# A change to a kernel

A Trainium2 kernel in raw Bass. Each change is traced through the code before it is run; then its result is given, and at the end why.

## The inputs

From the reference program:

~~~python
D_MODEL = 2048
BATCH = 1
SEQ = 256
DEPTH = 1
GRID_W = 64
CTX_LEN = 256
EPS = 1e-6
RWKV_HEADS = 16
RWKV_HEAD = 64
RWKV_DIM = RWKV_HEADS * RWKV_HEAD
DECAY_LORA = 96
AAA_LORA = 96
GATE_LORA = 256
N_DIR = 2
DECAY_SCALE = math.exp(-0.5)
LNX_EPS = 64e-5
MLA_HEADS = 16
Q_LORA = 512
KV_LORA = 512
QK_NOPE = 128
QK_ROPE = 64
V_HEAD = 128
ROPE_THETA = 10000.0
ATTN_SCALE = (QK_NOPE + QK_ROPE) ** -0.5
Q_BLOCK = 128
D_FF = 5632
CONV_W = 3
N_BRANCH = 2
RWKV_IN = 3 * RWKV_DIM + N_DIR * DECAY_LORA + N_DIR * AAA_LORA + GATE_LORA
MLA_IN = Q_LORA + KV_LORA + QK_ROPE
GATE_IN = N_BRANCH * D_MODEL
D_IN = RWKV_IN + MLA_IN + GATE_IN
RWKV_SPLITS = [RWKV_DIM, 2 * RWKV_DIM, 3 * RWKV_DIM,
               3 * RWKV_DIM + N_DIR * DECAY_LORA,
               3 * RWKV_DIM + N_DIR * (DECAY_LORA + AAA_LORA)]
DEPTH_2 = 2
D_MIX = D_MODEL
SSD_WIDTH = D_MIX // 2
SSD_HEAD_DIM = 64
SSD_HEADS = SSD_WIDTH // SSD_HEAD_DIM
SSD_GROUPS = 2
SSD_STATE = 128
SSD_CONV = 4
def setup_inputs(seed=0):
    out = dict(first_inputs(seed))
    for name, value in second_inputs(seed + 1).items():
        if name != "x":
            out[name + "_2"] = value
    return out
def setup_inputs(seed=0):
    import zlib
    import numpy as np
    out = dict(_drawn_inputs(seed))
    spreads = {}
    factors = {'norm_mix_pre': 4.386,
     'norm_mix_post': 7.419,
     'norm_ffn_pre': 6.316,
     'norm_ffn_post': 8.0,
     'rwkv_k_k': 6.653,
     'rwkv_k_a': 5.606,
     'rwkv_lnx_w': 8.0,
     'rwkv_lnx_b': 7.663,
     'mla_q_norm': 8.0,
     'mla_kv_norm': 8.0,
     'gate_b': 8.0,
     'ffn_conv_b': 8.0,
     'norm_w_2': 3.899,
     'ssd_conv_b_2': 4.838,
     'ssd_norm_w_2': 6.78,
     'cfm_conv_b_2': 8.0,
     'cfm_ln_w_2': 8.0,
     'cfm_ln_b_2': 8.0,
     'att_q_norm_w_2': 8.0,
     'att_k_norm_w_2': 8.0,
     'att_lambda_q1_2': 8.0,
     'att_lambda_k1_2': 8.0,
     'att_lambda_q2_2': 5.026,
     'att_lambda_k2_2': 3.764,
     'att_subln_w_2': 8.0,
     'ssd_d_2': 64.0}
    for name, (base, spread) in spreads.items():
        noise = np.random.default_rng([zlib.crc32(name.encode()), seed]).standard_normal(out[name].shape)
        drawn = base * np.exp(spread * noise) if base else spread * noise
        out[name] = __import__('jax').numpy.asarray(drawn.astype(out[name].dtype))
    for name, factor in factors.items():
        out[name] = (out[name] * factor).astype(out[name].dtype)
    return out
~~~

## The kernel

This version passes the check below. Parts that the changes do not touch are left out, as marked.

~~~python
import math
from contextlib import ExitStack, contextmanager
import numpy as np
import concourse.bass as bass
from concourse import mybir
F32 = mybir.dt.float32
ACT = mybir.ActivationFunctionType
ALU = mybir.AluOpType
AX = mybir.AxisListType.X
P = 128
T = 256
D = 2048
DC = D // P
EPS = 1e-6
R_DIM, R_HEADS, R_HEAD = 1024, 16, 64
RC = R_DIM // P
DLORA, GLORA = 96, 256
DECAY_SCALE = math.exp(-0.5)
# ... lines 19 to 72 left out
def _pack_front(a):
# ... lines 74 to 78 left out
    first = _tiles(w[:, R_DIM:R_DIM + 512])
# ... lines 80 to 112 left out
def _pack_columns_2(a, l):
# ... lines 114 to 125 left out
    for n, _ in COLS_2:
        if n == 'lam':
            cols.append(lam)
        elif n == 'dt_b':
            cols.append(wide(a['ssd_dt_bias_2'][l]))
        elif n == 'a_log':
            cols.append(wide(a['ssd_a_log_2'][l]))
        else:
# ... lines 134 to 140 stand in the diff
    i = np.arange(P)
    c = {}
    c['ident'] = np.eye(P)
    c['ones'] = np.ones((P, P))
    c['halves'] = (i[:, None] // 64 == i[None, :] // 64).astype(float)
# ... lines 146 to 154 left out
    t = np.arange(T)
    f = (np.float32(10000.0) ** (-np.arange(0, 32, 2, dtype=np.float32) / np.float32(32))).astype(np.float32)
# ... lines 157 to 160 left out
    f2 = (1.0 / (np.float32(10000.0) ** (np.arange(0, 64, 2, dtype=np.float32) / np.float32(64)))).astype(np.float32)
    ang = t[None, :].astype(np.float32) * f2[i % 32][:, None]
    c['cos_att'], c['sin_att'] = np.cos(ang), np.sin(ang)
    c['upto'] = np.stack([(i[:, None] + P * s <= t[None, :]).astype(float) for s in range(2)], 1)
    fwd = np.stack([i[:, None] < i[None, :], i[:, None] <= i[None, :]], 1)
# ... lines 166 to 172 stand in the diff
    future = np.where(i[:, None] >= i[None, :], 0.0, -1e30)
    c['future3'] = np.concatenate([future, np.zeros((P, P)), future], 1)
    return np.concatenate([np.asarray(c[n], np.float32).reshape(P, -1) for n, _ in CONSTS], 1)
class Line:
    def __init__(self, sem):
# ... lines 178 to 197 left out
        before = {}
# ... lines 199 to 210 left out
def build_program(nc, A, out):
    ctx = ExitStack()
    with ctx:
# ... lines 214 to 220 left out
        arena = ctx.enter_context(nc.sbuf_tensor("arena", [P, ARENA], F32))
        ps = ctx.enter_context(nc.psum_tensor("ps", [P, 8, 512], F32))
        A = {**A, **{k: nc.dram_tensor(k, [P, DC * T], F32, kind="Internal").ap() for k in ("keep_h", "keep_o")},
             'keep_v': nc.dram_tensor("keep_v", [P, RC * T], F32, kind="Internal").ap(),
             **{k: nc.dram_tensor(k, [64, 1024], F32, kind="Internal").ap() for k in ("pack", "pack_y", "pack_t")}}
        V, S, G, M = nc.vector, nc.scalar, nc.gpsimd, nc.tensor
        def line(name):
            return Line(ctx.enter_context(nc.semaphore(name)))
        def view(off, *dims):
            n = int(np.prod(dims))
            assert off + n <= ARENA, (off, dims)
            v = arena[:, off:off + n]
            if len(dims) == 1:
                return v
            names = "abcde"[:len(dims)]
            return v.rearrange(f"p ({' '.join(names)}) -> p {' '.join(names)}",
                               **{x: d for x, d in zip(names, dims)})
        def C(name, *dims):
            at, n = CON[name]
            v = con[:, at:at + n]
            if len(dims) < 2:
                return v
            names = "abcde"[:len(dims)]
            return v.rearrange(f"p ({' '.join(names)}) -> p {' '.join(names)}",
                               **{x: d for x, d in zip(names, dims)})
# ... lines 246 to 252 left out
        dve_step, act_step, pool_step = line("dve_step"), line("act_step"), line("pool_step")
# ... lines 254 to 260 left out
        def stream_weights(sp):
            def load(n, s):
                sp.dma_start(ring[:, s].rearrange("p k n -> p (k n)"),
                                               A['weights'][n, :, :] if isinstance(n, int) else
                                               A['weights'][bass.ds(n, 1), :, :].rearrange("a p n -> p (a n)"))\
                    .then_inc(filled[s].sem, filled[s].up(sp, 16))
            def loads(first, n):
                with turns(sp, n // SLOTS, {slot_left: SLOTS, **{f: 16 for f in filled}}) as i:
                    for s in range(SLOTS):
                        sp.wait_ge(slot_left.sem, slot_left.due(sp))
# ... lines 271 to 273 left out
            sp.wait_ge(slot_left.sem, slot_left.due(sp))
            for n in range(SLOTS, ADA_TILES):
                sp.wait_ge(slot_left.sem, slot_left.due(sp))
# ... lines 277 to 331 left out
        def rms(X, chunks, width, feats, sq, rstd, bank=0):
            step = max(1, chunks // 4)
            def act(a, squares=True, root=True):
                for c in range(0, chunks if squares else 0, step):
                    S.activation(sq[:, c:c + step], X[:, c:c + step], ACT.Square).then_inc(squared.sem, squared.up(a))
# ... lines 337 to 457 left out
        def front_act(a):
# ... lines 459 to 463 left out
            def row(g):
                a.wait_ge(row_mm.sem, g + 1)
                S.copy(rows[:, g % 2], ps[:, 7, :]).then_inc(row_ready.sem, 1)
# ... lines 467 to 483 left out
        def front_dve(v):
# ... lines 485 to 495 left out
            def scale(j):
# ... lines 497 to 523 left out
        def shift(eng, step, X, parts, segs, mu, tmp):
# ... lines 525 to 528 left out
            E.tensor_tensor(tmp[:, :, 1:T - 1], X[:, :, 0:T - 2], X[:, :, 2:T], ALU.add)\
                .then_inc(step.sem, step.up(eng))
            E.tensor_copy(tmp[:, :, 0:1], X[:, :, 1:2]).then_inc(step.sem, step.up(eng))
            E.tensor_copy(tmp[:, :, T - 1:T], X[:, :, T - 2:T - 1]).then_inc(step.sem, step.up(eng))
            eng.wait_ge(step.sem, step.now(eng))
            E.tensor_scalar(tmp, tmp, 0.5, None, ALU.mult).then_inc(step.sem, step.up(eng))
            eng.wait_ge(step.sem, step.now(eng))
            E.tensor_tensor(tmp, tmp, X, ALU.subtract).then_inc(step.sem, step.up(eng))
            eng.wait_ge(step.sem, step.now(eng))
            t2 = tmp.rearrange("p (c s) t -> p c (s t)", s=n)
            E.tensor_tensor(t2, t2, mu.unsqueeze(2).to_broadcast([parts, mu.shape[1], n * T]), ALU.mult)\
                .then_inc(step.sem, step.up(eng))
            eng.wait_ge(step.sem, step.now(eng))
            E.tensor_tensor(X, X, tmp, ALU.add).then_inc(step.sem, step.up(eng))
            eng.wait_ge(step.sem, step.now(eng))
# ... lines 544 to 558 left out
        def late_sums(v, first, last):
            for n in range(first, last):
                s, b, kt = n % LATE_SLOTS, n // 4, n % 4
                v.wait_ge(late_in[s].sem, late_in[s].due(v, 16))
                for k in range(WK):
                    c = csil[:, kt * WK + k, 1:2]
                    if kt == 0 and k == 0:
                        ins = V.tensor_scalar(part[:, b], late[:, s, k], c, None, ALU.mult)
                    else:
                        v.wait_ge(late_summed.sem, late_summed.now(v))
                        ins = V.scalar_tensor_tensor(part[:, b], late[:, s, k], c, part[:, b], ALU.mult, ALU.add)
                    ins.then_inc(late_summed.sem, late_summed.up(v))
# ... lines 571 to 593 left out
        def win_act(a):
            def evict(dst, src):
                a.wait_ge(win.full[0].sem, win.full[0].due(a))
                S.copy(dst, src).then_inc(win.free[0].sem, win.free[0].up(a))
# ... lines 598 to 607 left out
            S.copy(cq[:], ps[:, 0:4, 0:T]).then_inc(act_step.sem, act_step.up(a))
# ... lines 609 to 673 left out
        def latents_dve(v):
# ... lines 675 to 682 left out
            V.tensor_tensor(kr, ps[:, 2, 0:T], C('sin_mla'), ALU.mult).then_inc(dve_step.sem, dve_step.up(v))
# ... lines 684 to 711 left out
        def mla_pe(p):
            slot_of = {}
            def unit(g, u):
# ... lines 715 to 726 left out
                first = u in ("qr", "qn0", "kn0", "v0")
# ... lines 728 to 826 left out
        def mla_act(a):
            rw_loads(a)
            def unit_copy(g, u):
                a.wait_ge(unit_mm.sem, unit_made(g, u))
                S.copy(unit_into(g, u), ps[:, unit_bank(u), :]).then_inc(unit_act.sem, 1)
            def exps(g, h):
                b0 = score_banks(g, h)
                a.wait_ge(s_max.sem, 4 * g + h + 1)
                for qt in range(2):
                    ins = S.activation(pr[:, h % 2, qt], ps[:, b0 + qt, :], ACT.Exp,
                                       bias=mx[:, h % 2, 2 + qt:3 + qt], scale=ATTN_SCALE,
                                       accum_out=mx[:, h % 2, 4 + qt:5 + qt])
                ins.then_inc(s_exp.sem, 1)
# ... lines 840 to 924 left out
        HF = 4
        JOBS = 8
        y_acc, k_acc = view(0, RC, T), view(2048, RC, T)
        upw = view(4096, 2, 2, R_DIM)
        RB = 20992
        scratch = ring[:].rearrange("p s k n -> p (s k n)")
        AR = scratch[:, 0:4096].rearrange("p (b c l t) -> p b c l t", b=2, c=HF, l=2)
        PX = scratch[:, 4096:8192].rearrange("p (b x h t) -> p b x h t", b=2, x=2, h=8)
        BT, KT, tC = view(RB, 2, HF, T), view(RB + 2048, 2, HF, T), view(RB + 4096, HF, T)
        tok = view(RB + 5120, 2, 2, 512)
        MR = view(RB + 7168, 2, 8, 2, P)
        TR = view(RB + 11264, 2, 8, P)
        Gv = view(RB + 13312, 2, 512)
        U0, U = view(RB + 14336, 2, 512), view(RB + 15360, 2, 512)
# ... lines 939 to 945 stand in the diff
        fm, fr = view(RB + 21760, 2, 2, HF), view(RB + 21776, 2, 2, HF)
        ksq = view(RB + 7168, RC, 2 * T)
        kk_of = [view(0, RC, T), kv[:, 0:RC, 0:T]]
        one_less = small[:, 0:RC]
        L = {n: line(f"rw_{n}") for n in (
            "w_mm a_mm tri_mm p_mm t_mm mr_mm tr_mm g_mm z5_mm x5_mm z6_mm fin_mm u0_mm u_mm s_mm sr_mm y_mm "
            "sig_in a_in dec_in kd_in ab_ready kt_ready r_ready p_in pk_out pk_in subst yt_in y_out unpacked "
            "tok_in mr_in tr_in g_in z5_in x5_in z6_in fin_in zero5 zero6 u0_in u_in s_in sr_in y_in "
            "v_mm v_in sq_in ss_mm root_in inv_in kkb_mm kk_in ones_in").split()}
        ev = {n: x.sem for n, x in L.items()}
# ... lines 956 to 960 left out
        def direction(n, x):
            return x if n // 2 % 2 == 0 else 1 - x
# ... lines 963 to 980 left out
        def rw_sp(sp):
            scr, scr_y, scr_t = A['pack'], A['pack_y'], A['pack_t']
            blocks = lambda m, x, b: m[x * 32 + b * 8:x * 32 + b * 8 + 8, :].rearrange("h (r s) -> r h s", r=32)
            for n in range(JOBS):
                px = PX[:, n % 2]
                sp.wait_ge(ev['p_in'], 2 * n + 2)
                for x in range(2):
                    for b in range(4):
                        o = 32 * b
                        sp.dma_start(blocks(scr, x, b), px[o:o + 32, x, :, o:o + 32]).then_inc(ev['pk_out'], 16)
# ... lines 991 to 1003 stand in the diff
                    for b in range(d, 3 + d):
                        o, at = 32 * b, 32 * (b % 2)
                        sp.dma_start(Yx[o:o + 32, x, :, at:at + 32], blocks(other, x, b)).then_inc(ev['unpacked'], 16)
            sp.wait_ge(ring_free.sem, 1)
        def rw_pe(p):
            vtok = lambda n, x, h: kv[:, RC + n % 2 * HF + h % 4,
                                      n // 4 * T + x * P + h // 4 * 64:n // 4 * T + x * P + h // 4 * 64 + 64]
            def values():
                p.wait_ge(rw_zero.sem, 3)
                for g in range(8):
# ... lines 1014 to 1016 left out
                    for c in range(2):
                        for t in range(2):
                            at = g // 4 * T + t * P
                            mm = M.transpose(ps[:, bank, (2 * c + t) * P:(2 * c + t + 1) * P],
                                             kv[:, RC + g % 4 * 2 + c, at:at + P], C('ident'))
                    mm.then_inc(ev['v_mm'], 1)
            def key_sums():
                for c in range(RC):
                    p.wait_ge(ev['sq_in'], c + 1)
                    mm = M.matmul(ps[64:80, 0, :], C('heads')[:, c * 16:(c + 1) * 16], ksq[:, c],
# ... lines 1027 to 1034 left out
            def decay_loras(n):
                s, hf, q, i, b = job(n)
                for x in range(2):
                    at = q * T + x * P
                    mm = M.matmul(ps[:, x, :], wa[0:DLORA + 1, direction(n, x), at:at + P],
                                  upw[0:DLORA + 1, 0, direction(n, x), hf * 512:hf * 512 + 512], start=True, stop=True)
                mm.then_inc(ev['w_mm'], 1)
            def rate_loras(n):
                s, hf, q, i, b = job(n)
                for c in range(HF):
                    for x in range(2):
                        at, d, f = q * T + x * P, direction(n, x), (hf * HF + c) * P
                        mm = M.matmul(ps[:, 2 + c // 2, c % 2 * T + x * P:c % 2 * T + x * P + P],
                                      upw[0:DLORA + 1, 1, d, f:f + P], wa[0:DLORA + 1, 2 + d, at:at + P],
                                      start=True, stop=True)
                mm.then_inc(ev['a_mm'], 1)
            def cumulate(n):
                p.wait_ge(ev['sig_in'], n + 1)
# ... lines 1053 to 1061 stand in the diff
                p.wait_ge(ev['ab_ready'], n + 1)
                for x in range(2):
                    t = slice(x * P, x * P + P)
                    for c in range(HF):
                        for e in (0, 64):
                            rows, lane = BT[e:e + 64, b, c, t], AR[e:e + 64, b, c, 0, t]
                            lhs, rhs = (rows, lane) if direction(n, x) == 0 else (lane, rows)
                            mm = M.matmul(ps[:, 4 + 2 * x + e // 64, c * P:(c + 1) * P], lhs, rhs, start=True, stop=True)
                    mm.then_inc(ev['p_mm'], 1)
            def turn_over(n):
                p.wait_ge(ev['p_in'], 2 * n + 2)
                p.wait_ge(ev['kt_ready'], n + 1)
                for k, src in enumerate((BT, KT)):
# ... lines 1075 to 1078 left out
                    for x in range(2):
                        for c in range(HF):
                            mm = M.transpose(ps[:, 6 - 2 * k + x, c * P:(c + 1) * P],
                                             src[:, n % 2, c, x * P:x * P + P], C('ident'))
                        mm.then_inc(ev['t_mm'], 1)
            def key_products(n):
                b, emit = n % 2, n >= 4
                if n == 0:
                    p.wait_ge(ev['kk_in'], 1)
                if 1 <= n <= 6:
                    p.wait_ge(ev['s_in'], 2 * n)
                if n - 1 >= 4:
                    p.wait_ge(ev['y_in'], 2 * (n - 1 - 4) + 2)
# ... lines 1092 to 1125 left out
            def key_values(n):
                emit = n >= 4
                for x in range(2):
                    p.wait_ge(ev['mr_in'], mr_count(n, 4 if emit else x + 1))
# ... lines 1130 to 1134 left out
            def merge_32_first(n):
                p.wait_ge(ev['p_in'], min(2 * n + 4, 2 * JOBS))
# ... lines 1137 to 1182 left out
            def state_values(n, x):
# ... lines 1184 to 1189 left out
                for c in range(HF):
                    for e in (0, 64):
                        mm = M.matmul(ps[:, 2 * x + e // 64, c * 64:(c + 1) * 64], AR[e:e + 64, b, c, 0, t],
                                      st[e:e + 64, hf * HF + c], start=True, stop=True)
                mm.then_inc(ev['u0_mm'], 1)
            def state_reads(n, x):
# ... lines 1196 to 1198 left out
                if n + 1 < JOBS:
# ... lines 1200 to 1202 left out
                t, st = slice(x * P, x * P + P), St[:, direction(n, x)]
                for c in range(HF):
                    for e in (0, 64):
                        mm = M.matmul(ps[e:e + 64, 4 + x, c * P:(c + 1) * P], st[e:e + 64, hf * HF + c],
                                      AR[e:e + 64, b, c, 1, t], start=True, stop=True)
                mm.then_inc(ev['sr_mm'], 1)
            def chain(n):
                s, hf, q, i, b = job(n)
                emit = q == 1
# ... lines 1212 to 1214 left out
                for x in range(2):
                    p.wait_ge(ev['u0_in'], 2 * n + x + 1)
                    for h in range(8):
                        o = slice(h * 64, (h + 1) * 64)
                        mm = M.matmul(ps[:, 6 + x, o], px[:, x, h], U0[:, x, o], start=True, stop=True)
# ... lines 1220 to 1225 stand in the diff
                            o = ps[64 * e:64 * e + 64, x, c * 64:(c + 1) * 64]
                            M.matmul(o, tok[:, 1, x, at], vtok(n, x, h), start=True, stop=False)
# ... lines 1228 to 1233 stand in the diff
                                h = 4 * e + c
                                o = ps[64 * e:64 * e + 64, 2 + x, c * P:(c + 1) * P]
                                M.matmul(o, vtok(n, x, h), MR[:, x, h, 1], start=True, stop=False)
# ... lines 1237 to 1247 stand in the diff
            key_sums()
            p.wait_ge(ev['root_in'], 1)
            p.wait_ge(ev['v_in'], 8)
            p.wait_ge(ev['ones_in'], 1)
            loras(0)
            cumulate(0)
            p.wait_ge(ev['a_in'], 1)
            key_norms(0, 0)
            p.wait_ge(ev['dec_in'], 1)
            own_products(0)
            for n in range(JOBS):
                more = n + 1 < JOBS
                if n == 3:
                    key_norms(1, 2)
# ... lines 1262 to 1269 stand in the diff
                key_products(n)
                if n >= 4:
                    rate_products(n)
                if more:
                    p.wait_ge(ev['dec_in'], n + 2)
# ... lines 1275 to 1277 left out
                    own_products(n + 1)
                state_values(n, 0)
                state_reads(n, 0)
                merge_32_first(n)
# ... lines 1282 to 1287 stand in the diff
        def rw_act(a):
            def key_squares():
                for c in range(RC):
# ... lines 1291 to 1318 stand in the diff
                a.wait_ge(ev['a_in'], n + 1)
                for c in range(HF):
                    f = hf * HF + c
                    ins = S.activation(KT[:, b, c], BT[:, b, c], ACT.Identity, scale=K('k_a', f),
                                       bias=one_less[:, f:f + 1])
                ins.then_inc(ev['kd_in'], 1)
            def turned(n):
                for k in range(2):
                    for x in range(2):
                        a.wait_ge(ev['t_mm'], 4 * n + 2 * k + x + 1)
                        S.copy(tok[:, k, x], ps[:, 6 - 2 * k + x, :]).then_inc(ev['tok_in'], 1)
            def key_values(n):
                for x in range(2):
                    a.wait_ge(ev['g_mm'], 2 * n + x + 1)
# ... lines 1333 to 1339 stand in the diff
                a.wait_ge(ev['z5_mm'], n + 1)
                w5 = ps[:, 6, :].rearrange("p (x h t) -> p x h t", x=2, h=8)
                S.copy(W5[32:64], w5[32:64])
                S.copy(W5[96:128], w5[96:128]).then_inc(ev['z5_in'], 1)
                a.wait_ge(ev['x5_mm'], n + 1)
                x5 = ps[:, 7, :].rearrange("p (x h t) -> p x h t", x=2, h=8)
                for x in range(2):
                    if direction(n, x) == 0:
                        S.copy(px[0:32, x, :, 32:64], x5[0:32, x])
                        S.copy(Yx[32:64, x, :, 0:32], x5[32:64, x])
                        ins = S.copy(px[64:96, x, :, 96:128], x5[64:96, x])
                    else:
                        S.copy(px[32:64, x, :, 0:32], x5[32:64, x])
                        S.copy(Yx[64:96, x, :, 32:64], x5[64:96, x])
                        ins = S.copy(px[96:128, x, :, 64:96], x5[96:128, x])
                ins.then_inc(ev['x5_in'], 1)
                reads_copy(n, 1)
                for x in range(2):
                    a.wait_ge(ev['z6_mm'], 2 * n + x + 1)
                    S.copy(W6[64:128, x], ps[64:128, 6 + x, :].rearrange("p (h t) -> p h t", h=8))\
                        .then_inc(ev['z6_in'], 1)
                for x in range(2):
                    a.wait_ge(ev['fin_mm'], 2 * n + x + 1)
                    src = ps[:, 6 + x, :].rearrange("p (h t) -> p h t", h=8)
                    if direction(n, x) == 0:
                        ins = S.copy(px[0:64, x, :, 64:128], src[0:64])
                    else:
                        ins = S.copy(px[64:128, x, :, 0:64], src[64:128])
                    ins.then_inc(ev['fin_in'], 1)
            def reads_copy(n, x):
                s, hf, q, i, b = job(n)
                if q == 1 and i == 0:
                    a.wait_ge(ev['sr_mm'], 2 * (n - 4) + x + 1)
                    S.copy(y_acc[:, hf * HF:hf * HF + HF, x * P:(x + 1) * P],
# ... lines 1374 to 1390 stand in the diff
                    key_rates(n + 1)
                key_values(n)
                merges(n)
                chain(n)
        def rw_pool(g):
            def reads(n):
                s, hf, q, i, b = job(n)
                g.wait_ge(ev['dec_in'], n + 1)
                G.tensor_tensor(AR[:, b, :, 1], AR[:, b, :, 1], rr[:, hf * HF:hf * HF + HF], ALU.mult)\
                    .then_inc(ev['r_ready'], 1)
                g.wait_ge(ev['r_ready'], n - 3)
            def clear(n):
                px = PX[:, n % 2]
                x = 0 if direction(n, 0) == 1 else 1
# ... lines 1405 to 1414 left out
            for n in range(-1, JOBS):
                if n + 2 < JOBS and n + 2 >= 4:
                    reads(n + 2)
                if n + 1 < JOBS:
                    clear(n + 1)
        def rw_dve(v):
            def step(ins):
                ins.then_inc(dve_step.sem, dve_step.up(v))
                v.wait_ge(dve_step.sem, dve_step.now(v))
# ... lines 1424 to 1435 left out
            def own_keys(q, b0):
                v.wait_ge(ev['kkb_mm'], q + 1)
                for c in range(RC):
                    ins = V.scalar_tensor_tensor(kk_of[q][:, c], kv[:, c, q * T:(q + 1) * T], K('k_k', c),
                                                 ps[:, b0 + c // 2, c % 2 * T:(c % 2 + 1) * T], ALU.mult, ALU.mult)
                ins.then_inc(ev['kk_in'], 1)
                v.wait_ge(ev['kk_in'], q + 1)
            def own_factors(n):
# ... lines 1444 to 1451 left out
                V.tensor_tensor(bt, bt, tC, ALU.mult).then_inc(ev['ab_ready'], 1)
            def key_factors(n):
# ... lines 1454 to 1456 left out
                if q == 0:
                    step(V.tensor_tensor(kt, kt, k, ALU.mult))
                    V.tensor_tensor(kt, kt, tC, ALU.mult).then_inc(dve_step.sem, dve_step.up(v))
                elif i == 0:
                    step(V.tensor_tensor(k_acc[:, f], kt, k, ALU.mult))
                    V.tensor_tensor(kt, k_acc[:, f], tC, ALU.mult).then_inc(dve_step.sem, dve_step.up(v))
                else:
                    step(V.tensor_tensor(kt, kt, k, ALU.mult))
                    step(V.tensor_tensor(k_acc[:, f], k_acc[:, f], kt, ALU.add))
                    V.tensor_tensor(kt, kt, tC, ALU.mult).then_inc(dve_step.sem, dve_step.up(v))
# ... lines 1467 to 1473 left out
            def own_products(n):
                for x in range(2):
                    v.wait_ge(ev['p_mm'], 2 * n + x + 1)
                    V.tensor_tensor(PX[:, n % 2, x], ps[:, 4 + 2 * x:6 + 2 * x, :].rearrange("p b (c t) -> p (b c) t", c=4),
                                    over(C('causal', 2, 2, P)[:, 0, 0], 8, P), ALU.mult).then_inc(ev['p_in'], 1)
            def key_products(n):
                emit = n >= 4
                mask = C('causal', 2, 2 * P)
                for x in range(2):
                    d = direction(n, x)
                    if not emit:
# ... lines 1485 to 1494 left out
            def rate_masks(n):
                mask = C('causal', 2, 2 * P)
                for x in range(2 if n >= 4 else 0):
                    v.wait_ge(ev['tr_mm'], 2 * (n - 4) + x + 1)
                    V.tensor_tensor(TR[:, x], ps[:, 2 * x:2 * x + 2, :].rearrange("p b (c t) -> p (b c) t", c=4),
                                    over(mask[:, direction(n, x), P:2 * P], 8, P), ALU.mult).then_inc(ev['tr_in'], 1)
# ... lines 1501 to 1516 stand in the diff
                        ins.then_inc(ev['subst'], 1)
            def first_values(n):
                for x in range(2):
                    v.wait_ge(ev['u0_mm'], 2 * n + x + 1)
                    if x == 0:
                        v.wait_ge(ev['g_in'], 2 * n + 2)
                    V.tensor_tensor(U0[:, x].rearrange("p (b t) -> p b t", b=2), ps[:, 2 * x:2 * x + 2, 0:256],
                                    Gv[:, x].rearrange("p (b t) -> p b t", b=2), ALU.add).then_inc(ev['u0_in'], 1)
            def states(n):
                s, hf, q, i, b = job(n)
                for x in range(2):
                    st = St[:, direction(n, x), hf * HF:hf * HF + HF]
                    v.wait_ge(ev['s_mm'], 2 * n + x + 1)
                    step(V.tensor_tensor(st, st, ps[:, x, 0:256].rearrange("p (c t) -> p c t", c=HF), ALU.add))
                    V.tensor_tensor(st, st, spread(fr[:, b, x], HF, 64), ALU.mult).then_inc(ev['s_in'], 1)
                v.wait_ge(ev['s_in'], 2 * n + 2)
            def outputs(n):
                s, hf, q, i, b = job(n)
                for x in range(2):
                    y = y_acc[:, hf * HF:hf * HF + HF, x * P:(x + 1) * P]
                    bank = lambda k: ps[:, k, :].rearrange("p (c t) -> p c t", c=HF)
# ... lines 1538 to 1542 left out
                    V.tensor_tensor(y, y, bank(2 + x), ALU.add).then_inc(ev['y_in'], 1)
                v.wait_ge(ev['y_in'], 2 * (n - 4) + 2)
# ... lines 1545 to 1617 left out
        def post_dve(v):
# ... lines 1619 to 1636 left out
            for c in range(RC):
                ins = V.tensor_scalar(yc[:, c], yc[:, c], K('lnx_w', c), K('lnx_b', c), ALU.mult, ALU.add)
                ins.then_inc(dve_step.sem, dve_step.up(v))
# ... lines 1640 to 1669 left out
        def drain(eng, copy, half, n_turns, dst):
# ... lines 1671 to 1687 left out
        def merge_act(a):
# ... lines 1689 to 1691 left out
            drain(a, S.copy, 0, 2, yb)
            drain(a, S.copy, 0, 2, yb[:, DC:])
# ... lines 1694 to 1696 left out
            with turns(a, 4, {**bg.per(), gate_in: 2, gate_used: 2}) as i:
                for h in range(2):
                    a.wait_ge(bg.full[h].sem, bg.full[h].due(a))
                    a.wait_ge(gate_used.sem, gate_used.due(a))
                    for s in range(4):
                        ins = S.activation(gt[:, h, s], ps[:, 4 * h + s, 0:T], ACT.Sigmoid,
                                           bias=K('gate_b', 0, 2 * DC)[:, bass.ds(i * 8 + (4 * h + s), 1)])
                        if s == 3:
                            ins.then_inc(gate_in.sem, gate_in.up(a))
# ... lines 1706 to 1733 left out
        def wait(eng, name, n=1):
# ... lines 1735 to 1739 left out
        def out_pe(p, ktiles, moving, before, second=None, squares=4):
# ... lines 1741 to 1798 left out
        def wout_act(a):
# ... lines 1800 to 1802 left out
            for k in range(DC):
                ins = S.activation(hs[:, k, 0:T], xT[:, k], ACT.Copy, scale=cx2[:, k:k + 1])
            ins.then_inc(nb["xs"].sem, nb["xs"].up(a))
# ... lines 1806 to 1845 left out
        def ffn_act(a):
# ... lines 1847 to 1849 left out
            with turns(a, FB, {conv_ready: 1, gelu_ready: 1}) as i:
                a.wait_ge(conv_ready.sem, conv_ready.due(a))
                for s in range(4):
                    ins = S.activation(ge[:, s], cv[:, s], ACT.Gelu_apprx_tanh,
                                       bias=K('conv_b', 0, FC)[:, bass.ds(i * 4 + s, 1)])
                ins.then_inc(gelu_ready.sem, gelu_ready.up(a))
# ... lines 1856 to 1937 left out
        def norm2_act(a, l):
# ... lines 1939 to 1941 left out
            for g in range(4):
                wait(a, "scaled")
                for c in range(4 * g, 4 * g + 4):
                    ins = S.activation(hB[:, c], hB[:, c], ACT.Copy, scale=K2(l, 'norm', c))
                ins.then_inc(nb["hb"].sem, nb["hb"].up(a))
# ... lines 1947 to 1960 left out
        def mix_pe(p, l):
            block = lambda n, extra=None: column_block(p, mb, n % 2, 4, lambda kc: hB[:, kc, :], extra=extra)
            second = lambda bank: ps[:, bank, T:2 * T]
            def cumulative():
                p.wait_ge(N['z_in'].sem, N['z_in'].due(p))
                p.wait_ge(N['a_in'].sem, N['a_in'].due(p))
# ... lines 1967 to 1972 left out
            def sums(bank, src):
# ... lines 1974 to 2023 left out
        def mix_act(a, l):
# ... lines 2025 to 2027 left out
            def drain_block(half, dst, extra=()):
# ... lines 2029 to 2031 left out
                S.copy(dst, ps[:, 4 * half:4 * half + 4, 0:T]).then_inc(act_step.sem, act_step.up(a))
# ... lines 2033 to 2044 left out
            S.activation(adt[:], adt[:], ACT.Exp, scale=-1.0).then_inc(act_step.sem, act_step.up(a))
            a.wait_ge(act_step.sem, act_step.now(a))
            S.activation(ea, K2(l, 'a_log', 0, 16), ACT.Exp).then_inc(N['ea'].sem, N['ea'].up(a))
# ... lines 2048 to 2078 left out
            S.copy(vT[:], ps[:, 2:4, :]).then_inc(act_step.sem, act_step.up(a))
# ... lines 2080 to 2082 left out
        def cfm_taps(eng, step, E, l, chunks):
            for c in chunks:
                E.tensor_scalar(cc[:, c], cu[:, c], K2(l, 'c_conv_w', 4 * (CFM_K - 1) + c),
                                               K2(l, 'c_conv_b', c), ALU.mult, ALU.add)\
                    .then_inc(step.sem, step.up(eng))
                eng.wait_ge(step.sem, step.now(eng))
            for j in range(1, CFM_K):
                for c in chunks:
                    if E is G:
                        E.tensor_scalar(ctap[:, j:T], cu[:, c, 0:T - j],
                                                       K2(l, 'c_conv_w', 4 * (CFM_K - 1 - j) + c), None, ALU.mult)\
                            .then_inc(step.sem, step.up(eng))
                        eng.wait_ge(step.sem, step.now(eng))
                        E.tensor_tensor(cc[:, c, j:T], cc[:, c, j:T], ctap[:, j:T], ALU.add)\
                            .then_inc(step.sem, step.up(eng))
                        eng.wait_ge(step.sem, step.now(eng))
                        continue
                    E.scalar_tensor_tensor(cc[:, c, j:T], cu[:, c, 0:T - j],
                                                          K2(l, 'c_conv_w', 4 * (CFM_K - 1 - j) + c), cc[:, c, j:T],
                                                          ALU.mult, ALU.add)\
                        .then_inc(step.sem, step.up(eng))
                    eng.wait_ge(step.sem, step.now(eng))
# ... lines 2105 to 2111 left out
        def mix_dve(v, l):
# ... lines 2113 to 2131 left out
            V.scalar_tensor_tensor(av[:], dtv[:], -1.0, over(ea, 2, S_HEADS), ALU.mult, ALU.mult)\
                .then_inc(N['a_in'].sem, N['a_in'].up(v))
            v.wait_ge(N['a_in'].sem, N['a_in'].now(v))
# ... lines 2135 to 2137 left out
            for n, c in enumerate(XORD):
# ... lines 2139 to 2145 left out
                for j in range(1, 4):
                    ins = V.scalar_tensor_tensor(dst[:, j:T], src[:, 0:T - j], K2(l, 's_conv_w', 12 * (3 - j) + c),
                                                 dst[:, j:T], ALU.mult, ALU.add)
                    ready = N['conv'] if j == 3 else dve_step
                    ins.then_inc(ready.sem, ready.up(v))
# ... lines 2151 to 2176 left out
            for half in range(2):
# ... lines 2178 to 2180 left out
                V.tensor_tensor(m, m, over(C('sin_att'), 4, T), ALU.mult).then_inc(dve_step.sem, dve_step.up(v))
                V.tensor_tensor(x, x, over(C('cos_att'), 4, T), ALU.mult).then_inc(dve_step.sem, dve_step.up(v))
# ... lines 2183 to 2196 left out
                V.tensor_tensor(cbm[:, g, 0:T], ps[:, 4 + g, 0:T], C('upto', 2, T)[:, 0], ALU.mult)\
                    .then_inc(dve_step.sem, dve_step.up(v))
                V.tensor_tensor(cbm[:, g, T:T + P], ps[:, 4 + g, T:T + P], C('upto', 2, T)[:, 1, P:T], ALU.mult)\
# ... lines 2200 to 2203 left out
        def ssd_pe(p):
            def sums(h):
# ... lines 2206 to 2226 left out
        def ssd_act(a):
            for h in range(S_HEADS):
                a.wait_ge(N['diff'].sem, N['diff'].due(a))
                S.activation(dd[:, h % 2], dd[:, h % 2], ACT.Exp).then_inc(N['dec'].sem, N['dec'].up(a))
            a.wait_ge(N['y_out'].sem, N['y_out'].due(a))
            rms_s[1](a, root=False)
        def ssd_dve(v, l):
# ... lines 2234 to 2266 left out
            v.sem_inc(N['y_out'].sem, N['y_out'].up(v))
# ... lines 2268 to 2270 left out
        def att_pe(p):
# ... lines 2272 to 2295 left out
            p.wait_ge(N['y_out'].sem, N['y_out'].due(p))
# ... lines 2297 to 2320 left out
        def att_act(a):
            def exps(h):
                a.wait_ge(at['s_max'].sem, at['s_max'].due(a))
                b = h % 2
                for c in range(2):
                    for qt, (lo, hi) in enumerate(((0, P), (P, P + T))):
                        n = 2 * c + qt
                        ins = S.activation(sa[:, b, c, lo:hi], sa[:, b, c, lo:hi], ACT.Exp,
                                           bias=small[:, 16 * b + 4 + n:16 * b + 5 + n], scale=1.0 / 8,
                                           accum_out=small[:, 16 * b + 8 + n:16 * b + 9 + n])
                ins.then_inc(at['s_exp'].sem, at['s_exp'].up(a))
            def turn(h):
                a.wait_ge(at['t_mm'].sem, at['t_mm'].due(a))
                S.copy(wT[:, h % 2], ps[:, 4 + h % 2, 0:384]).then_inc(at['t_in'].sem, at['t_in'].up(a))
# ... lines 2335 to 2345 left out
        def att_dve(v, l):
# ... lines 2347 to 2371 left out
            def mix(h):
# ... lines 2373 to 2380 left out
                for qt, (lo, hi) in enumerate(((0, P), (P, P + T))):
# ... lines 2382 to 2385 left out
                    ins = V.scalar_tensor_tensor(wt[:, b, lo:hi], sa[:, b, 0, lo:hi], r[:, qt:qt + 1],
                                                 sa[:, b, 1, lo:hi], ALU.mult, ALU.subtract)
                    ready = at['w_in'] if qt else dve_step
                    ins.then_inc(ready.sem, ready.up(v))
# ... lines 2390 to 2529 left out
def _inputs(a):
    a = {k: np.asarray(v) for k, v in a.items()}
    fm = lambda x: x.reshape(T, DC, P).transpose(2, 1, 0).reshape(P, DC * T)
# ... lines 2533 to 2558 left out
~~~

## The check

Each version is built for the chip and then run in the instruction-level simulator with its race detector on. The run must end, and the outputs must be finite and agree with the reference within bounds. A version can fail by a data race, a semaphore race, a deadlock, NaN or inf, wrong values, a read of memory that it has not written, or a refusal by the build. The simulator fills memory that was never written with NaN and refuses most reads of bytes that still belong to an earlier tile. The race detector takes semaphore waits and drains, with what follows from them, as order. Queue order serves between TensorE's matmuls and transposes, except in the row-tile case below; on another engine it does not order a compute instruction's write after an earlier compute instruction's read, whatever the distance. It also counts as data races, when nothing orders them, two engines on one PSUM bank and 32-partition quadrant, reads included; two matmuls from different row tiles of one tiling mode into one bank and quadrant; and two Pool instructions in which different Q7 cores both read or both write the same 16 partitions, the cores being counted from each operand's start partition. A wait on an engine's compute instruction covers its earlier compute instructions. Most reads of SBUF or PSUM bytes last written under another tensor's name are refused, padding included.

## Change 1, to the kernel above

~~~diff
--- before.py
+++ after.py
@@ -134,7 +134,7 @@
             cols.append(_columns(np.asarray(parts[n]).reshape(-1)))
     return np.concatenate(cols, 1)
 CONSTS = [('ident', P), ('ones', P), ('halves', P), ('rot_mla', P), ('rot_att', P), ('cos_mla', T), ('sin_mla', T),
-          ('cos_att', T), ('sin_att', T), ('upto', 2 * T), ('causal', 2 * 2 * P), ('tri', 2 * 2 * P),
+          ('cos_att', T), ('sin_att', T), ('upto', 2 * T), ('causal', 2 * 2 * P), ('sums', 2 * (P + 1)),
           ('heads', 8 * 16), ('fold', 2), ('future3', 3 * P)]
 CON, N_CON = _places(CONSTS)
 def _constants():
@@ -166,7 +166,8 @@
     bwd = np.stack([i[:, None] > i[None, :], i[:, None] >= i[None, :]], 1)
     c['causal'] = np.stack([fwd, bwd], 1)
     to_mid = np.stack([i <= 63, i >= 63], 1).astype(float)
-    c['tri'] = c['causal'] - to_mid[:, :, None, None]
+    j = np.arange(P + 1)[None, :]
+    c['sums'] = np.stack([i[:, None] < j, i[:, None] >= j], 1) - to_mid[:, :, None]
     head = lambda n: 2 * n + i // 64
     c['heads'] = np.stack([head(n)[:, None] == np.arange(16)[None, :] for n in range(8)], 1)
     c['fold'] = i[:, None] % 32 == np.arange(2)[None, :]
@@ -939,7 +940,7 @@
         W6, W5 = view(RB + 20480, 2, 8, 64), view(RB + 15360, 2, 8, 32)
         St = view(RB + 16384, 2, RC, 64)
         Yx = view(RB + 17408, 2, 8, 64)
-        pk, Yk, YTk = (view(RB + 18432 + 1024 * n, 32, 32)[0:64] for n in range(3))
+        pk, YTk = (view(RB + 18432 + 2048 * n, 32, 32)[0:64] for n in range(2))
         ptmp = view(RB + 21504, 256)[0:64]
         headT = view(RB + 18432, RC, P)[64:80]
         inv = view(RB + 19456, 2 * T)[64:80]
@@ -991,13 +992,13 @@
                 sp.wait_ge(ev['pk_out'], 128 * (n + 1))
                 sp.dma_start(pk.rearrange("p r s -> p (r s)"), scr).then_inc(ev['pk_in'], 16)
                 sp.wait_ge(ev['subst'], n + 1)
-                sp.dma_start(scr_y, Yk.rearrange("p r s -> p (r s)")).then_inc(ev['y_out'], 16)
+                sp.dma_start(scr_y, pk.rearrange("p r s -> p (r s)")).then_inc(ev['y_out'], 16)
                 sp.wait_ge(ev['yt_in'], n + 1)
                 sp.dma_start(scr_t, YTk.rearrange("p r s -> p (r s)")).then_inc(ev['y_out'], 16)
                 sp.wait_ge(ev['y_out'], 32 * (n + 1))
                 for x in range(2):
                     d = direction(n, x)
-                    kept, other = (scr_t, scr_y) if d == 0 else (scr_y, scr_t)
+                    kept, other = (scr_y, scr_t) if d == 0 else (scr_t, scr_y)
                     for b in range(4):
                         o = 32 * b
                         sp.dma_start(px[o:o + 32, x, :, o:o + 32], blocks(kept, x, b)).then_inc(ev['unpacked'], 16)
@@ -1053,9 +1054,9 @@
                 sig = KT[:, n % 2].rearrange("p c t -> p (c t)")
                 for x in range(2):
                     for c in range(HF):
-                        mm = M.matmul(ps[:, 4 + 2 * x + c // 2, c % 2 * T:c % 2 * T + T],
+                        mm = M.matmul(ps[:, 4 + 2 * x + c // 2, c % 2 * T:c % 2 * T + P + 1],
                                       sig[:, x * 512 + c * P:x * 512 + (c + 1) * P],
-                                      C('tri', 2, 2 * P)[:, direction(n, x)], start=True, stop=True)
+                                      C('sums', 2, P + 1)[:, direction(n, x)], start=True, stop=True)
                 mm.then_inc(ev['tri_mm'], 1)
             def own_products(n):
                 b = n % 2
@@ -1220,6 +1221,8 @@
                     mm.then_inc(ev['u_mm'], 1)
                 for x in range(2):
                     p.wait_ge(ev['u_in'], 2 * n + x + 1)
+                    if n + 2 < JOBS and x == 0:
+                        p.wait_ge(ev['sig_in'], n + 3)
                     for c in range(HF if s < 3 else 0):
                         for e in range(2):
                             at, h = slice((2 * c + e) * 64, (2 * c + e + 1) * 64), 4 * e + c
@@ -1228,6 +1231,8 @@
                             mm = M.matmul(o, tok[:, 0, x, at], U[:, x, h * 64:(h + 1) * 64], start=False, stop=True)
                     if s < 3:
                         mm.then_inc(ev['s_mm'], 1)
+                    if emit and n + 2 < JOBS:
+                        p.wait_ge(ev['a_in'], n + 3)
                     if emit:
                         for c in range(HF):
                             for e in range(2):
@@ -1237,11 +1242,8 @@
                                 mm = M.matmul(o, U[:, x, h * 64:(h + 1) * 64], TR[:, x, h], start=False, stop=True)
                         mm.then_inc(ev['y_mm'], 1)
             def loras(n):
-                m = n - 2
-                if m >= 0 and m // 2 < 3:
-                    p.wait_ge(ev['s_in'], 2 * m + 2)
-                if m >= 4:
-                    p.wait_ge(ev['y_in'], 2 * (m - 4) + 2)
+                if n >= 2:
+                    p.wait_ge(ev['u0_in'], 2 * (n - 2) + 2)
                 decay_loras(n)
                 rate_loras(n)
             values()
@@ -1262,8 +1264,9 @@
                 if n == 0:
                     p.wait_ge(ev['kk_in'], 1)
                 turn_over(n)
+                if n == 0:
+                    loras(1)
                 if more:
-                    loras(n + 1)
                     p.wait_ge(ev['tok_in'], 4 * n + 4)
                     cumulate(n + 1)
                     p.wait_ge(ev['a_in'], n + 2)
@@ -1282,6 +1285,8 @@
                 state_values(n, 1)
                 merge_32_second(n)
                 state_reads(n, 1)
+                if n + 2 < JOBS:
+                    loras(n + 2)
                 merge_64(n)
                 chain(n)
             p.sem_inc(ring_free.sem, 1)
@@ -1291,28 +1296,28 @@
                     S.activation(ksq[:, c], kv[:, c], ACT.Square, scale=K('k_k', c)).then_inc(ev['sq_in'], 1)
                 a.wait_ge(ev['ss_mm'], 1)
                 S.activation(inv, ps[64:80, 0, :], ACT.Sqrt).then_inc(ev['root_in'], 1)
-            def gates(n):
-                b = n % 2
+            def decay_gates(n):
                 a.wait_ge(ev['w_mm'], n + 1)
-                S.activation(KT[:, b].rearrange("p c t -> p (c t)"), ps[:, 0:2, :].rearrange("p b t -> p (b t)"),
+                S.activation(KT[:, n % 2].rearrange("p c t -> p (c t)"), ps[:, 0:2, :].rearrange("p b t -> p (b t)"),
                              ACT.Sigmoid).then_inc(ev['sig_in'], 1)
+            def rate_gates(n):
                 a.wait_ge(ev['a_mm'], n + 1)
-                S.activation(BT[:, b].rearrange("p c t -> p (c t)"), ps[:, 2:4, :].rearrange("p b t -> p (b t)"),
+                S.activation(BT[:, n % 2].rearrange("p c t -> p (c t)"), ps[:, 2:4, :].rearrange("p b t -> p (b t)"),
                              ACT.Sigmoid).then_inc(ev['a_in'], 1)
             def decays(n):
                 s, hf, q, i, b = job(n)
                 a.wait_ge(ev['tri_mm'], n + 1)
-                sums = ps[:].rearrange("p b t -> p (b t)")[:, 2048:4096]\
-                    .rearrange("p (x c l t) -> p x c l t", x=2, c=HF, l=2)
-                by_x = lambda m: m.rearrange("p c (x t) -> p x c t", x=2)
-                S.activation(by_x(AR[:, b, :, 0]), sums[:, :, :, 0], ACT.Exp, scale=-DECAY_SCALE)
-                S.activation(by_x(tC), sums[:, :, :, 1], ACT.Exp, scale=DECAY_SCALE)
-                if q == 1:
-                    S.activation(by_x(AR[:, b, :, 1]), sums[:, :, :, 1], ACT.Exp, scale=-DECAY_SCALE)
+                sums = ps[:].rearrange("p b t -> p (b t)")[:, 2048:4096].rearrange("p (x c t) -> p x c t", x=2, c=HF)
                 for x in range(2):
-                    first, last = (0, P - 1) if direction(n, x) == 0 else (P - 1, 0)
-                    S.activation(fm[:, b, x], sums[:, x, :, 0, first], ACT.Exp, scale=DECAY_SCALE)
-                    ins = S.activation(fr[:, b, x], sums[:, x, :, 1, last], ACT.Exp, scale=-DECAY_SCALE)
+                    t = slice(x * P, (x + 1) * P)
+                    first, last = (0, P) if direction(n, x) == 0 else (P, 0)
+                    less, upto = (slice(0, P), slice(1, P + 1)) if direction(n, x) == 0 else (slice(1, P + 1), slice(0, P))
+                    S.activation(AR[:, b, :, 0, t], sums[:, x, :, less], ACT.Exp, scale=-DECAY_SCALE)
+                    S.activation(tC[:, :, t], sums[:, x, :, upto], ACT.Exp, scale=DECAY_SCALE)
+                    if q == 1:
+                        S.activation(AR[:, b, :, 1, t], sums[:, x, :, upto], ACT.Exp, scale=-DECAY_SCALE)
+                    S.activation(fm[:, b, x], sums[:, x, :, first], ACT.Exp, scale=DECAY_SCALE)
+                    ins = S.activation(fr[:, b, x], sums[:, x, :, last], ACT.Exp, scale=-DECAY_SCALE)
                 ins.then_inc(ev['dec_in'], 1)
             def key_rates(n):
                 s, hf, q, i, b = job(n)
@@ -1333,7 +1338,7 @@
                     S.copy(Gv[:, x], ps[:, (4 if n >= 4 else 6) + x, :]).then_inc(ev['g_in'], 1)
             def turn_inverse(n):
                 a.wait_ge(ev['subst'], n + 1)
-                S.copy(YTk.rearrange("p r s -> p s r"), Yk).then_inc(ev['yt_in'], 1)
+                S.copy(YTk.rearrange("p r s -> p s r"), pk).then_inc(ev['yt_in'], 1)
             def merges(n):
                 px = PX[:, n % 2]
                 reads_copy(n, 0)
@@ -1374,17 +1379,22 @@
                            ps[:, 4 + x, :].rearrange("p (c t) -> p c t", c=HF)).then_inc(ev['sr_in'], 1)
             def chain(n):
                 for x in range(2):
+                    if n + 2 < JOBS:
+                        (decay_gates, rate_gates)[x](n + 2)
                     a.wait_ge(ev['u_mm'], 2 * n + x + 1)
                     S.copy(U[:, x], ps[:, 6 + x, :]).then_inc(ev['u_in'], 1)
             key_squares()
-            gates(0)
+            decay_gates(0)
+            rate_gates(0)
             decays(0)
             key_rates(0)
             for n in range(JOBS):
                 more = n + 1 < JOBS
                 turned(n)
+                if n == 0:
+                    decay_gates(1)
+                    rate_gates(1)
                 if more:
-                    gates(n + 1)
                     decays(n + 1)
                 turn_inverse(n)
                 if more:
@@ -1501,16 +1511,15 @@
             def substitute(n, rows):
                 if 0 in rows:
                     v.wait_ge(ev['pk_in'], 16 * (n + 1))
-                    step(V.tensor_copy(Yk, pk.rearrange("p r s -> p s r")))
-                    step(V.memset(Yk.rearrange("p r s -> p (r s)")[:, 0:1024:33], 1.0))
+                    step(V.memset(pk.rearrange("p r s -> p (r s)")[:, 0:1024:33], 1.0))
                 for j in rows:
                     if j == 0:
                         continue
                     m = 31 - j
-                    t = ptmp[:, 0:m * j].rearrange("p (i c) -> p i c", i=m)
-                    step(V.tensor_tensor(t, pk[:, j, j + 1:32].unsqueeze(2).to_broadcast([64, m, j]),
-                                         Yk[:, j, 0:j].unsqueeze(1).to_broadcast([64, m, j]), ALU.mult))
-                    ins = V.tensor_tensor(Yk[:, j + 1:32, 0:j], Yk[:, j + 1:32, 0:j], t, ALU.add)
+                    t = ptmp[:, 0:m * j].rearrange("p (c i) -> p c i", i=m)
+                    step(V.tensor_tensor(t, pk[:, 0:j, j].unsqueeze(2).to_broadcast([64, j, m]),
+                                         pk[:, j, j + 1:32].unsqueeze(1).to_broadcast([64, j, m]), ALU.mult))
+                    ins = V.tensor_tensor(pk[:, 0:j, j + 1:32], pk[:, 0:j, j + 1:32], t, ALU.add)
                     if j < 30:
                         step(ins)
                     else:
~~~

### Trace

1. Hunks in order.
   - `CONSTS`: `tri` (512 columns) becomes `sums` (258), so later constants move down.
   - `_constants`: `c['sums']`, shape [128, 2, 129].
   - Views: `Yk` goes; `YTk` is at RB+20480.
   - `rw_sp`: `scr_y` is filled from `pk`; `kept` and `other` swap.
   - `cumulate`: N = 129 instead of 256, banks 4 to 7.
   - PE `chain`: new waits on `sig_in` and `a_in`.
   - `loras`: waits on `s_in`/`y_in` replaced by `u0_in`.
   - PE loop: `loras(1)` in trip 0, `loras(n + 2)` before `merge_64(n)`.
   - ACT: `gates` split in two; `decays` re-indexed; `turn_inverse` reads `pk`; the gates move into `chain`.
   - DVE `substitute`: runs in place in `pk`.

2. Values of `sums`. Direction 0, column j holds [i < j] minus [i <= 63]. The old "less" plane is columns 0..127. The old "upto" plane, i <= j, is column j+1, hence `slice(1, P + 1)`. Direction 1 holds [i >= j]: "upto" is columns 0..127, and "less" (i > j) is columns 1..128. Old `first` at direction 1 was column 127 of i > j, an empty sum; the new column 128 is also empty. Old `last` was column 127 of i <= j, all rows; the new column 128 of i < j is also all rows. For direction 1 `last` is column 0, all rows. Equal.

3. PSUM shapes. Output starts at `c % 2 * T`, so it covers 0..128 or 256..384 of one bank: legal. The ACT view x stride 1024, c stride 256 is bank 4+2x+c//2 at c%2*256. Slices are [128, 4, 128] against `AR[:, b, :, 0, t]` and `tC[:, :, t]`, and [128, 4] for `fm` and `fr`. Only written columns 0..128 are read. Each `start=True` clears the bank's bits without touching data, as the Trainium skill's PSUM page states, and no group here accumulates. Closed.

4. Is the in-place substitution right? The old form started with `Yk[i, c] = pk[c, i]` and added `pk[j, i] * Yk[j, c]` for i > j, c < j. With Z[c, i] = Y[i, c], this is Z[c, i] += P[j, i] * Z[c, j]. The new code multiplies `pk[:, 0:j, j]` by `pk[:, j, j + 1:32]`. Is row j still the original at trip j? Row j changes only at trips j' with j inside `0:j'`, so later ones. Trip 1: in0 [64,1,30], output `pk[:, 0:1, 2:32]`. Trip 16: j=16, m=15, `t` has 240 of 256 columns. Trip 30: m=1, `t` [64,30,1]. The stride-33 memset reaches 31*33 = 1023, and the diagonal is never an operand. Every dependent pair has `step` between. Correct.

5. Transposes. `pk` ends as Y transposed, and `YTk` as Y. Previously `scr_y` held Y and `scr_t` its transpose, with direction 0 keeping `scr_t`. The swapped tuple keeps `scr_y`, the same matrix. Consistent.

6. Does anything still read `pk` when trip n+1 loads it? The readers are the `scr_y` DMA and `turn_inverse(n)`. SP waits `yt_in` n+1 and `y_out` 32(n+1) before it reaches trip n+1's `pk_in` DMA, and `subst` n+1 covers DVE. The next DVE memset waits on that DMA. `YTk` shares columns with `W6`, but uses partitions 0 to 63 while ACT writes `W6[64:128]`; its address also equals the old one, 18432+2048. Closed.

7. Banks 0 to 3 under the earlier `loras(n + 2)`. Last use before it is `first_values(n)`, reading banks 2x..2x+1; `u0_in` 2n+2 orders that. State reads of chain(n-1) are covered by `key_products(n)` waiting `s_in` 2n (n 1..6), and its outputs by `y_in` from n=5. Then chain(n) writes banks 0/1: PE waits `sig_in` n+3, made by `decay_gates(n + 2)`. For emitting jobs banks 2/3 wait `a_in` n+3. Trip 0: needs 3, gates 0, 1, 2 give 3. Trip 4: both need 7. Trips 6 and 7 have no further job and no wait.

8. At n=2 there is no `a_in` wait, and `key_norms(1, 2)` opens trip 3 in banks 2 to 5. Does it meet `rate_gates(4)`? ACT runs that before U's x=1 copy, and PE waits `u_in` 6 in chain(2). A wait on an engine's compute instruction covers its earlier compute instructions, so the read is over.

9. Deadlock? ACT in chain needs `w_mm` n+3 and `a_mm` n+3, both issued before `merge_64(n)`. PE's `a_in` at x=0 needs `rate_gates`, which follows only U's x=0 copy, whose `u_mm` PE issued earlier. `u0_in` 2n+2 needs `u0_mm` from `state_values(n, 1)`, earlier on PE, and `g_in`, earlier on ACT than the merges. The printed waits hold no cycle; the DVE call order is left out.

10. KT and BT slot n%2 are overwritten by job n+2 during chain(n). PE readers `turn_over(n)`, the key and rate products precede `loras(n + 2)`, and `w_mm` n+3 covers them. DVE writers precede through `ab_ready` and `kt_ready`, and ACT's own `key_rates(n)` through `kd_in`, DVE and PE. `chain` reads only `tok`, `vtok`, `MR`, `TR` and U. Closed.

11. The removed `s_in` wait had a second effect. `decays(n + 1)` writes `fr[:, (n+1)%2]`, which DVE `states(n - 1)` reads: `spread(fr[:, b, x], HF, 64)`. Formerly ACT waited `w_mm` n+2, issued after PE's `s_in` 2n. Now the `tri_mm` it waits for comes from `cumulate(n + 1)`, ahead of `key_products(n)`, where the remaining `s_in` wait stands. For n=1, `decays(2)` writes `fr[:, 0]` while `states(0)` could still be reading.

12. What else orders them? `turn_over(n)` waits `kt_ready` n+1, from DVE `key_factors(n)`. If DVE runs that after `states(n - 1)`, the wait covers it; if before, only the left-out lines 1075 to 1078 and the DVE loop could. The DVE call order lies in left-out lines, so this link stays open. By contrast `tC` is closed by `kt_ready`, as `key_factors(n)` is its last reader. AR slot n-1's PE state reads precede `cumulate(n + 1)` on PE.

13. Startup: `loras(1)` follows PE's `kk_in` 1, so banks 0 to 3 are free of `key_norms(0, 0)`; ACT runs the job 1 gates after `turned(0)` and before `decays(1)`. `cumulate(1)` needs `sig_in` 2 and `a_in` 2 follows: both served.

14. Weighing. Values, shapes, banks and counts agree, and no failure is established from printed lines. The riskiest new access is the `fr` write of `decays(n + 1)` against `states(n - 1)`, ordered if `kt_ready` follows `states` on DVE. If it does not, a data race comes first. Since that is unproven, the forecast is a pass with considerable doubt; its best closed risk, the PSUM reuse, rests on `p.wait_ge(ev['sig_in'], n + 3)`.

Verdict before the run: it passes the check (chance of passing: 57 in 100).

### Result

The version failed with a data race.

~~~text
RaceCondition: Single-core race (core 0)
WRITE(arena) without proper synchronization with prior op READ(arena) which is DVE instruction #587, but this WRITE is only synchronized with DVE instructions through #554.
Prior Instruction I-12232 : DVE TensorTensor wait:S[dve_step]>=190 out=[dt.float32@arena_set+37376:[[43480, 128], [1, 256]]] in=[dt.float32@arena_set+37376:[[43480, 128], [1, 256]], dt.float32@arena_set+42768:[[43480, 128], [1, 4], [0, 64]]] op=AluOpType.mult  update:S[rw_s_in]++1
Current Instruction I-9823 : ACT Activation out=[dt.float32@arena_set+42768:[[43480, 128], [1, 4]]] in=[dt.float32@ps_set+2048:[[4096, 128], [256, 4]], 0, -0.6065306597126334, 0] func=ActivationFunctionType.Exp 
~~~

## Trying a fix

Step 11 found this fault. The prior op reads `fr[:, 0, 0]` at 42768 (RB + 21776) in `states(0)`; the current ACT Exp is `decays(2)` overwriting it. DVE is known only through #554, short of #587. ACT needs `s_in` 2n - 2 directly, beside the write.

~~~diff
--- before.py
+++ after.py
@@ -1308,4 +1308,6 @@
                 s, hf, q, i, b = job(n)
                 a.wait_ge(ev['tri_mm'], n + 1)
+                if n >= 2:
+                    a.wait_ge(ev['s_in'], 2 * n - 2)
                 sums = ps[:].rearrange("p b t -> p (b t)")[:, 2048:4096].rearrange("p (x c t) -> p x c t", x=2, c=HF)
                 for x in range(2):
~~~

`decays(n)` now follows both `s_in` increments of `states(n - 2)`, so both `fr` slots are safe. The largest count, 12 at n = 7, is one PE already awaits. The old `loras` wait reached ACT through `w_mm` before the same call, so a new cycle is unlikely. The main doubt is a second race, hidden by the first, from the earlier gates or the removed `y_in` wait. Chance of passing: 80 in 100.

The patched version passed the check.

The run confirms that the added wait removes the race and that the check reports no other fault; the patched version was not run on a chip. The patch cures the fault. "ACT needs `s_in` 2n - 2 directly" is too strong: a PE wait ahead of `cumulate` would reach ACT through `tri_mm`. The wait also holds back the `AR`, `tC` and `fm` writes, though the fault is in `fr`. The rest of the change stays.

## Why change 1 failed

The deciding rule, from the check, is that a write on one engine must be ordered after an earlier read by another, through semaphore waits or drains and what follows from them. Formerly `gates(n + 1)` waited for `w_mm`, which PE produced after its `s_in` wait. For the same job, `u0_in` is raised before `states` runs. The Trainium skill's architecture overview calls unsynchronised access to one memory a real hazard, so a chip could scale the state by the wrong factor (not run).

The trace in hindsight. Step 14 went wrong. Step 11 had the exact pair and the wait that had ordered it. Step 12 rightly left the link open: `kt_ready` would cover it "If DVE runs that after `states(n - 1)`". Step 14 then forecast a pass on that unproven order. The message shows that the condition did not hold for n = 1, since the write was ordered after DVE only through #554.

Printed code argued against that order: `turn_over(n)` already waits `kt_ready` n+1, yet both the old `loras(n + 1)` and `key_products(n)` came after it and waited for `s_in` 2n. If `kt_ready` covered `states(n - 1)`, both waits would have been needless for that order.

Step 7 was right about banks 0 to 3, but treated `u0_in` 2n+2 as a replacement for those banks only; `u0_in` does not cover the later `fr` read. Step 10 says that `chain` reads only `tok`, `vtok`, `MR`, `TR` and U; its printed matmul also reads `px` and `U0`, but neither lies in KT or BT, so its conclusion stands. Step 14 calls the PSUM reuse closed, and the passing run of the patched version does not contradict that.

To carry over. When a change swaps a completion wait for an earlier one so that work can start sooner, list every buffer the old wait protected on every engine downstream, small per-job factors included, and find what still orders each; where that lies in left-out lines, count the link as open.
